# A change to a kernel

A Trainium2 kernel in Tile. Each change is traced through the code before it is run; then its result is given, and at the end why.

## The inputs

From the reference program:

~~~python
D_MODEL = 1024
BATCH = 1
SEQ = 1024
DEPTH = 2
GRID_W = 64
CTX_LEN = 256
EPS = 1e-6
POOL_GROUPS = 4
POOL_WINDOWS = (2, 4, 8, 16)
POOL_WIDTH = D_MODEL // 4
POOL_GROUP_DIM = POOL_WIDTH // POOL_GROUPS
HEAD_DIM = 128
N_Q_HEADS = (D_MODEL - POOL_WIDTH) // HEAD_DIM
N_KV_HEADS = 2
ATT_WIDTH = N_Q_HEADS * HEAD_DIM
KV_WIDTH = N_KV_HEADS * HEAD_DIM
Q_BLOCK = 128
ROPE_THETA = 10000.0
ROPE_FREQS = HEAD_DIM // 4
EVEN_SPLITS = (POOL_WIDTH, 2 * POOL_WIDTH, 2 * POOL_WIDTH + ATT_WIDTH,
               2 * POOL_WIDTH + ATT_WIDTH + KV_WIDTH, 2 * POOL_WIDTH + ATT_WIDTH + 2 * KV_WIDTH)
EVEN_IN = 2 * POOL_WIDTH + 2 * ATT_WIDTH + 2 * KV_WIDTH
EVEN_MIX = POOL_WIDTH + ATT_WIDTH
HY_ORDER = 2
HY_WIDTH = 3 * D_MODEL // 4
HY_EMB = 33
HY_BANDS = (HY_EMB - 1) // 2
HY_HIDDEN = 64
HY_DECAY_TARGET = 1e-2
HY_FAST_DECAY = 0.3
HY_SLOW_DECAY = 1.5
FN_WIDTH = D_MODEL - HY_WIDTH
ODD_IN = (HY_ORDER + 2) * HY_WIDTH + 2 * FN_WIDTH
ODD_MIX = HY_WIDTH + FN_WIDTH
def setup_inputs(seed=0):
    out = dict(first_inputs(seed))
    for name, value in second_inputs(seed + 1).items():
        if name != "x":
            out[name + "_2"] = value
    return out
def setup_inputs(seed=0):
    import zlib
    import numpy as np
    out = dict(_drawn_inputs(seed))
    spreads = {}
    factors = {'ctx': 8.0,
     'c_ctx': 5.512,
     'b_mod': 5.807,
     'norm_g': 2.7,
     'pool_scale': 5.599,
     'q_norm_g': 8.0,
     'k_norm_g': 8.0,
     'hy_conv_b': 8.0,
     'hy_b1': 7.104,
     'hy_b2': 5.239,
     'hy_freq': 8.0,
     'ssm_a_re_2': 200.0,
     'ssm_a_im_2': 28.344,
     'ssm_log_dt_2': 30.288,
     'ssm_b_re_2': 39.384,
     'ssm_b_im_2': 39.648,
     'ssm_c_re_2': 39.376,
     'ssm_c_im_2': 39.736}
    for name, (base, spread) in spreads.items():
        noise = np.random.default_rng([zlib.crc32(name.encode()), seed]).standard_normal(out[name].shape)
        drawn = base * np.exp(spread * noise) if base else spread * noise
        out[name] = jnp.asarray(drawn.astype(out[name].dtype))
    for name, factor in factors.items():
        out[name] = (out[name] * factor).astype(out[name].dtype)
    return out
~~~

## The kernel

This version passes the check below. Parts that the changes do not touch are left out, as marked.

~~~python
import math
from contextlib import ExitStack
import numpy as np
import concourse.bass as bass
import concourse.tile as tile
from concourse import mybir
from concourse.masks import make_identity
F32 = mybir.dt.float32
F32R = mybir.dt.float32r
AF = mybir.ActivationFunctionType
ALU = mybir.AluOpType
AX = mybir.AxisListType
PSUM = bass.MemoryType.PSUM
DRAM = bass.MemoryType.DRAM
P = 128
D = 1024
KT = D // P
L = 1024
HB = 512
CTX = 256
NT = 40
NS = 5
EPS = 1e-6
LN_EPS = 1e-5
ALPHA = 4 ** 0.25
FFN_KT = 22
FFN_CHUNKS = ((0, 6), (6, 12), (12, 17), (17, 22))
HALVES = (slice(0, HB), slice(HB, 2 * HB))
VECS = (("norm_g", 16), ("b_mod", 48), ("q_norm_g", 1), ("k_norm_g", 1), ("pool_scale", 2),
        ("hy_conv_w", 54), ("hy_conv_b", 18), ("final_g", 8), ("ssm_d_2", 8),
        ("ln_mix_g_2", 16), ("ln_mix_b_2", 16), ("ln_ffn_g_2", 16), ("ln_ffn_b_2", 16), ("cond", 16))
VOFF = {}
_o = 0
for _n, _w in VECS:
    VOFF[_n] = _o
    _o += _w
NVEC = _o
def weave(a, b, nb):
    done = 0.0
    for _ in a:
        done += nb
        while done >= 1.0:
            done -= 1.0
            if next(b, b) is b:
                break
    for _ in b:
        pass
class Core:
    def __init__(self, tc, ctx, d):
        self.tc, self.nc, self.d = tc, tc.nc, d
        nc = self.nc
        self.pool = ctx.enter_context(tc.tile_pool(name="sb", bufs=1))
        self.psum = ctx.enter_context(tc.tile_pool(name="ps", bufs=1, space=PSUM))
        self.dram = ctx.enter_context(tc.tile_pool(name="dr", bufs=1, space=DRAM))
        self.ident = self.c("ident", [P, P])
        make_identity(nc, self.ident)
        self.inv = self.c("inv", [P, 4])
        nc.gpsimd.memset(self.inv[:, 0:1], 1.0 / D)
        nc.gpsimd.memset(self.inv[:, 1:2], 1.0 / P)
        nc.gpsimd.memset(self.inv[:, 2:3], 1.0)
        nc.gpsimd.memset(self.inv[:, 3:4], 0.0)
        self.mhalf = self.c("mhalf", [P, 8])
        nc.gpsimd.memset(self.mhalf, -0.5)
        self.vec = self.c("vec", [P, NVEC])
        nc.sync.dma_start(self.vec, d["vecs"])
        self.bg = iter(())
    def tick(self, n=1):
        for _ in range(n):
            next(self.bg, None)
    def c(self, name, shape, dt=F32):
        return self.pool.tile(list(shape), dt, name=name, tag="c_" + name, bufs=1)
    def t(self, name, shape=(P, L), dt=F32):
        return self.pool.tile(list(shape), dt, name=name, tag="t", bufs=NT)
    def tr(self, name, shape=(P, L)):
        return self.t(name, shape, F32R)
    def s(self, name, shape, tag, bufs, dt=F32):
        return self.pool.tile(list(shape), dt, name=name, tag=tag, bufs=bufs)
    def scr(self, name, shape, dt=F32):
        return self.dram.tile(list(shape), dt, name=name, tag="d_" + name, bufs=1)
    def psB(self, name="pB", shape=(P, L)):
        return self.psum.tile(list(shape), F32, name=name, tag="B", bufs=2)
    def psb(self, name="pb", shape=(P, HB)):
        return self.psum.tile(list(shape), F32, name=name, tag="b", bufs=4)
    def v(self, name, i=0, n=1):
        o = VOFF[name] + i
        return self.vec[:, o:o + n]
    def weights(self, src, shape):
        nc = self.nc
        wt = self.s("wt", shape, "wt", 2)
        nc.sync.dma_start(wt, src)
        wh = self.s("wh", shape, "wh", 2, F32R)
        wl = self.s("wl", shape, "wl", 2, F32R)
        nc.scalar.copy(wh, wt)
        nc.vector.tensor_tensor(wl, wt, wh.bitcast(F32), op=ALU.subtract)
        return wh, wl
    def mm3(self, ps, lh, ll, rh, rl, first, last):
        mm = self.nc.tensor.matmul
        mm(ps, lh, rh, start=first, stop=False)
        mm(ps, lh, rl, start=False, stop=False)
        mm(ps, ll, rh, start=False, stop=last)
    def gemm(self, ps, w, acts, cols, order=None):
        wh, wl = w
        order = order or range(len(acts))
        for i, k in enumerate(order):
            h, l = acts[k]
            self.mm3(ps, wh[:, k], wl[:, k], h[:, cols], l[:, cols], i == 0, i == len(order) - 1)
    def split(self, src, h, l):
        self.nc.scalar.copy(h, src)
        self.nc.vector.tensor_tensor(l, src, h.bitcast(F32), op=ALU.subtract)
    def colsum(self, ps, acc, n, which, col0=0):
        for j in range(n):
            self.nc.tensor.matmul(ps[:, col0 + j:col0 + j + 1], acc[:, j * P:(j + 1) * P],
                                  self.inv[:, which:which + 1], start=True, stop=True)
    def rsqrt(self, var, n, eps):
        nc = self.nc
        v = self.s("rs_v", [P, 8], "rs_v", 4)
        r = self.s("rs_r", [P, 8], "rs_r", 4)
        nc.vector.tensor_scalar(v[:, :n], var, eps, None, op0=ALU.add)
        nc.gpsimd.tensor_tensor(r[:, :n], v[:, :n], self.mhalf[:, :n], op=ALU.pow)
        return r
    def bcast(self, ps, col, n):
        for j in range(n):
            self.nc.tensor.matmul(ps[:, j * P:(j + 1) * P], col[:, j:j + 1].to_broadcast([P, P]),
                                  self.ident, start=True, stop=True)
    def sq_acc(self, x, acc, first, n=HB):
        nc = self.nc
        if first:
            nc.scalar.activation(acc, x, AF.Square)
        else:
            q = self.s("sq", [P, HB], "s2", NS)
            nc.scalar.activation(q[:, :n], x, AF.Square)
            nc.vector.tensor_tensor(acc, acc, q[:, :n], op=ALU.add)
    def rms_half(self, xs, acc, hv, gain, shift, outs, n=HB):
        nc = self.nc
        m = n // P
        pc = self.psb("pc")
        self.colsum(pc, acc, m, 0)
        r = self.rsqrt(pc[:, :m], m, EPS)
        pr = self.psb("pr")
        self.bcast(pr, r, m)
        for k in range(KT):
            t = self.s("nt", [P, HB], "s2", NS)
            nc.vector.scalar_tensor_tensor(t[:, :n], xs[k][:, hv], gain[:, k:k + 1], pr[:, :n],
                                           op0=ALU.mult, op1=ALU.mult)
            h, l = outs[k]
            nc.scalar.activation(h[:, hv], t[:, :n], AF.Identity, bias=shift[:, k:k + 1])
            nc.vector.scalar_tensor_tensor(l[:, hv], t[:, :n], shift[:, k:k + 1], h[:, hv].bitcast(F32),
                                           op0=ALU.add, op1=ALU.subtract)
    def modulation0(self):
        nc, d = self.nc, self.d
        self.silu_c = self.c("silu_c", [P, 16])
        nc.scalar.activation(self.silu_c, self.v("cond", 0, 16), AF.Silu)
        mod = self.c("mod0", [P, 16, 2])
        pr = [self.psB("pmr") for _ in range(2)]
        for k in range(KT):
# ... lines 156 to 163 left out
        for c in range(2):
            nc.scalar.copy(rows[c][:2], pr[c][:2])
            for m in range(KT):
                o = 16 * c + 2 * m
                nc.tensor.matmul(pm[:, o:o + 2], rows[c][:2, m * P:(m + 1) * P], self.ident[:2, :2],
                                 start=True, stop=True)
        nc.vector.tensor_tensor(mod, pm[:, :32].rearrange("p (m c) -> p m c", c=2),
                                self.v("b_mod", 0, 16).unsqueeze(2).to_broadcast([P, 16, 2]), op=ALU.add)
        self.gain0 = self.c("gain0", [P, 2, KT])
        self.shift0 = self.c("shift0", [P, 2, KT])
        for c in range(2):
            nc.vector.scalar_tensor_tensor(self.gain0[:, c], mod[:, 8:16, c], 1.0, self.v("norm_g", 0, 8),
                                           op0=ALU.add, op1=ALU.mult)
            nc.vector.tensor_copy(self.shift0[:, c], mod[:, 0:8, c])
    def mod_cols(self, src, th, b0, out):
        nc = self.nc
        acc = self.t("macc")
        for k in range(KT):
            w = self.t("wm1")
            nc.sync.dma_start(w, src[k, th])
            c = self.silu_c[:, 2 * k:2 * k + 1]
            if k == 0:
                nc.vector.tensor_scalar(acc, w, c, None, op0=ALU.mult)
            else:
                nc.vector.scalar_tensor_tensor(acc, w, c, acc, op0=ALU.mult, op1=ALU.add)
            if k < KT - 1:
                yield
        pm = self.psb("pm1")
        self.colsum(pm, acc, 8, 2)
        nc.vector.tensor_tensor(out, pm[:, :8], self.v("b_mod", b0, 8), op=ALU.add)
        yield
    def load_consts(self):
        nc, d = self.nc, self.d
        self.rotT = self.c("rotT", [P, P])
        nc.sync.dma_start(self.rotT, d["rot_t"])
        self.poolc = self.c("poolc", [P, 34])
        nc.sync.dma_start(self.poolc, d["pool_c"])
        self.poolw = self.c("poolw", [P, 2, P])
        nc.sync.dma_start(self.poolw, d["pool_w"])
        self.hyw = self.c("hyw", [P, 3, 18])
        self.hyb = self.c("hyb", [P, 18])
        nc.vector.tensor_copy(self.hyw, self.v("hy_conv_w", 0, 54).rearrange("p (a b) -> p a b", a=3))
        nc.vector.tensor_copy(self.hyb, self.v("hy_conv_b", 0, 18))
    def panel(self, src, acts, name="pB", w=None):
        w = w or self.weights(src, [P, KT, P])
        pB = self.psB(name)
        for hv in HALVES:
            self.gemm(pB[:, hv], w, acts, hv)
        return pB
    def ev_norm(self):
        nc, d = self.nc, self.d
        self.tick(1)
        self.modulation0()
        xs = []
# ... lines 218 to 229 left out
        for k in range(KT):
            self.sq_acc(xc[k // 4][:, k % 4], cacc, k == 0, CTX)
        self.tick(5)
        hs = [(self.tr("hh"), self.tr("hl")) for _ in range(KT)]
        for hv in HALVES:
# ... lines 235 to 241 left out
    def pool_mix(self, i, pv, sg):
        nc = self.nc
        W = L + 16
# ... lines 245 to 250 left out
        add = lambda o, x, y: nc.vector.tensor_tensor(o, x, y, op=ALU.add)
# ... lines 252 to 276 left out
    def rope(self, qg, out):
        nc = self.nc
        rt = self.t("rt")
        for hv in HALVES:
            pr = self.psb("prot")
            nc.tensor.matmul(pr, self.rotT, qg[:, hv], start=True, stop=True)
            nc.vector.tensor_tensor(rt[:, hv], pr, self.rp_s[:, hv], op=ALU.mult)
        nc.vector.tensor_tensor(out, qg, self.rp_c, op=ALU.mult)
        nc.vector.tensor_tensor(out, out, rt, op=ALU.add)
    def head_scale(self, src, n, which):
        nc = self.nc
        sq = self.t("hsq")
        nc.scalar.activation(sq[:, :n], src, AF.Square)
        pc = self.psb("pcq")
        self.colsum(pc, sq, n // P, which)
        return self.rsqrt(pc[:, :n // P], n // P, EPS)
    def ev_in(self, hs, hc):
# ... lines 294 to 306 left out
        for h in range(6):
            pg = pg2[h] if h < 2 else self.panel(wsrc[14 + h], hs, "pbg")
            sg = self.t("bg")
            nc.scalar.activation(sg, pg, AF.Silu)
            nc.gpsimd.dma_start(self.bg_d[h], sg)
            self.tick(6)
        scls = []
        for h in range(6):
# ... lines 315 to 325 left out
            nc.gpsimd.dma_start(self.q_d[h, 1], ql.bitcast(F32))
            self.tick(8)
        ks = []
        kc = self.tr("kc", (P, 2, 2, CTX))
        for kv in range(2):
# ... lines 331 to 352 left out
            ks.append((kh, kl, kc[:, kv, 0], kc[:, kv, 1]))
            self.tick(8)
        vH = [self.tr("vH", (P, 4, CTX)) for _ in range(2)]
        vL = [self.tr("vL", (P, 4, CTX)) for _ in range(2)]
        vC = self.tr("vC", (P, 2, 2, CTX))
        ws = [self.weights(d["w_ev_v"][i], [P, 4, CTX]) for i in range(2)]
        for j in (4, 0, 1, 2, 3):
# ... lines 360 to 372 left out
            else:
                self.split(pv, vC[:, 0], vC[:, 1])
            self.tick(3)
        for i in range(2):
            pa = self.panel(wsrc[i], hs, "pav")
# ... lines 378 to 382 left out
    def ev_attn(self, ks, vs, scls):
# ... lines 384 to 387 left out
        def head(h):
            qh, ql = self.tr("qh"), self.tr("ql")
            nc.sync.dma_start(qh.bitcast(F32), self.q_d[h, 0])
            nc.sync.dma_start(ql.bitcast(F32), self.q_d[h, 1])
            bg = self.t("bgl")
            nc.sync.dma_start(bg, self.bg_d[h])
            heads[h] = qh, ql, scls[h], bg
        def scores(h, pr, es):
            qh, ql, scl, _ = heads[h]
# ... lines 397 to 407 left out
                st = self.s("st", [P, 8], "st", 6)
                sq = scl[:, qt:qt + 1]
                nc.vector.tensor_reduce(st[:, 1:2], pc[:, cc], axis=AX.X, op=ALU.max)
                nc.vector.tensor_reduce(st[:, 0:1], ps, axis=AX.X, op=ALU.max)
                nc.vector.tensor_scalar(st[:, 3:4], st[:, 0:1], st[:, 1:2], -1.0, op0=ALU.max, op1=ALU.mult)
                nc.vector.tensor_tensor(st[:, 3:4], st[:, 3:4], sq, op=ALU.mult)
                em = self.t("em")
                ec = self.s("ec", [P, CTX], "s1", 5)
                nc.scalar.activation(em, ps, AF.Exp, bias=st[:, 3:4], scale=sq, accum_out=st[:, 4:5])
                nc.scalar.activation(ec, pc[:, cc], AF.Exp, bias=st[:, 3:4], scale=sq, accum_out=st[:, 5:6])
                nc.vector.tensor_tensor(st[:, 6:7], st[:, 4:5], st[:, 5:6], op=ALU.add)
                nc.vector.reciprocal(st[:, 7:8], st[:, 6:7])
                nc.scalar.activation(em, em, AF.Copy, scale=st[:, 7:8])
                nc.vector.tensor_scalar(ec, ec, st[:, 7:8], None, op0=ALU.mult)
                es.append((ec, em))
                yield
        def output(h, pr, es):
            dc = slice((h // 3) * P, (h // 3 + 1) * P)
            pts = {}
            def weights_t(g):
                pt = self.psb("pt")
                for j in range(2):
                    kt = 2 * g + j
                    for i in range(2):
                        ec, em = es[i]
                        src = ec[:, kt * P:(kt + 1) * P] if kt < 2 else em[:, (kt - 2) * P:(kt - 1) * P]
                        o = (2 * j + i) * P
                        nc.tensor.transpose(pt[:, o:o + P], src, self.ident)
                pT = self.tr("pT", (P, 2, HB))
                self.split(pt, pT[:, 0], pT[:, 1])
                pts[g] = pT
            def product(g):
                pT = pts.pop(g)
                for j in range(2):
                    kt = 2 * g + j
                    if kt < 2:
                        vh, vl = vC[:, 0, kt, dc], vC[:, 1, kt, dc]
                    else:
                        tt = kt - 2
                        vh, vl = vH[tt // 4][:, tt % 4, dc], vL[tt // 4][:, tt % 4, dc]
                    c2 = slice(j * CTX, (j + 1) * CTX)
                    self.mm3(po[:, :CTX], vh, vl, pT[:, 0, c2], pT[:, 1, c2], kt == 0, kt == 9)
            weights_t(0)
            weights_t(1)
            yield
            po = self.psb("po")
            product(0)
            weights_t(2)
            yield
            product(1)
            yield
            weights_t(3)
            product(2)
            weights_t(4)
            product(3)
            yield
            product(4)
            cs = slice(pr * CTX, (pr + 1) * CTX)
            bg = heads[h][3]
            if h < 3:
                nc.vector.tensor_tensor(y[2 + h][:, cs], po[:, :CTX], bg[:, cs], op=ALU.mult)
                if pr == 3:
                    nc.gpsimd.dma_start(self.y_d[2 + h], y[2 + h])
            else:
                yo = self.s("yo", [P, CTX], "s1", 5)
                nc.vector.tensor_tensor(yo, po[:, :CTX], bg[:, cs], op=ALU.mult)
                self.split(yo, y[2 + h][0][:, cs], y[2 + h][1][:, cs])
        units = [(h, pr) for h in range(6) for pr in range(4)]
        head(0)
        es = []
        for _ in scores(*units[0], es):
            pass
        for n, (h, pr) in enumerate(units):
            if pr == 0:
                y[2 + h] = self.t("yf") if h < 3 else (self.tr("yh"), self.tr("yl"))
            if pr == 2 and h < 5:
                head(h + 1)
            nxt = []
            sc = scores(*units[n + 1], nxt) if n + 1 < len(units) else iter(())
            o = output(h, pr, es)
            next(o)
            next(sc, None)
            next(o)
            next(sc, None)
            next(o)
            next(sc, None)
            next(o)
            next(sc, None)
            next(o, None)
            es = nxt
            next(self.mod1, None)
            if n % 2:
                next(self.mod1, None)
            self.tick(1)
        for i in range(5):
            t = self.t("yr")
            nc.sync.dma_start(t, self.y_d[i])
            y[i] = self.tr("yh"), self.tr("yl")
            self.split(t, *y[i])
        return y
    def out_proj(self, wsrc, acts, evac, order=None, ticks=0):
        for hv in HALVES:
            for m in range(KT):
                w = self.weights(wsrc[m], [P, KT, P])
                pb = self.psb("pout")
                self.gemm(pb, w, acts, hv, order)
                evac(m, hv, pb)
                self.tick(ticks)
    def ev_out(self, y, x1_d):
        nc, d = self.nc, self.d
        xs = [self.t("x1") for _ in range(KT)]
        acc = self.t("acc1")
        def evac(m, hv, pb):
            xr = self.s("xr", [P, HB], "s2", NS)
            nc.gpsimd.dma_start(xr, d["x_t"][m][:, hv])
            nc.vector.scalar_tensor_tensor(xs[m][:, hv], pb, self.gate0[:, m:m + 1], xr, op0=ALU.mult, op1=ALU.add)
            nc.gpsimd.dma_start(x1_d[m][:, hv], xs[m][:, hv])
            self.sq_acc(xs[m][:, hv], acc[:, hv], m == 0)
        self.out_proj(d["w_evo"], y, evac, (5, 6, 7, 0, 1, 2, 3, 4), 1)
        return xs, acc
    def hy_filters(self):
        nc, d = self.nc, self.d
        emb = self.t("emb")
        nc.sync.dma_start(emb[:33], d["hy_emb"])
        w1 = self.s("hw1", [33, 64], "s1", 5)
        nc.sync.dma_start(w1, d["hy_w1"][0])
        w2 = self.s("hw2", [P, 64], "s1", 5)
        hv3 = self.c("hv3", [P, 3])
        for r in (slice(0, 64), slice(64, P)):
            nc.sync.dma_start(w2[r], d["hy_w2"][0])
            nc.sync.dma_start(hv3[r], d["hy_v"])
        yield
        ts, stt = nc.vector.tensor_scalar, nc.vector.scalar_tensor_tensor
        magic = 12582912.0
        c1, c2 = 6.28125, 0.0019350051879882812
        c3 = 2 * math.pi - c1 - c2
        pi = 3.1415925
        src = None
        for li in range(2):
            a, y = self.s("ha", [P, HB], "s2", NS), self.s("hn", [P, HB], "s2", NS)
            pb = self.psb("ph")
            for i, hv in enumerate(HALVES):
                r = slice(64 * i, 64 * i + 64)
                if li == 0:
                    nc.tensor.matmul(pb[r], w1, emb[:33, hv], start=True, stop=True)
                else:
                    nc.tensor.matmul(pb[r], w2[r], src[r], start=True, stop=True)
            ts(a, pb, hv3[:, li:li + 1], hv3[:, 2:3], op0=ALU.add, op1=ALU.mult)
            ts(y, a, 1.0 / (2 * math.pi), magic, op0=ALU.mult, op1=ALU.add)
            ts(y, y, magic, None, op0=ALU.subtract)
            for c in (c1, c2, c3):
                stt(a, y, -c, a, op0=ALU.mult, op1=ALU.add)
            ts(a, a, pi, -pi, op0=ALU.min, op1=ALU.max)
            src = self.s("hd", [P, HB], "s2", NS)
            nc.scalar.activation(src, a, AF.Sin)
            yield
        hl = self.tr("hsl", (P, 2, HB))
        self.split(src, hl[:, 0], hl[:, 1])
        hs = self.tr("hs", (P, 2, HB))
        for i in range(2):
            for part in range(2):
                nc.gpsimd.dma_start(hs[64 * part:64 * part + 64, i].bitcast(F32),
                                    hl[64 * i:64 * i + 64, part].bitcast(F32))
        self.hs2 = hs.rearrange("p a b -> p (a b)")
        yield
    def evac(self, pb):
        t = self.s("ev", [P, HB], "s2", NS)
        self.nc.scalar.copy(t, pb)
        return t
    def cpair(self, out, a, b, sg):
        tt = self.nc.vector.tensor_tensor
        o = out.rearrange("p x c n -> p (x c) n")
        ends, mid = o[:, 0::3], o[:, 2:0:-1]
        bs = b[:, ::-1]
        tt(ends if sg > 0 else mid, a, bs, op=ALU.subtract)
        tt(mid if sg > 0 else ends, a, bs, op=ALU.add)
    def dft8(self, x, sg, sl):
        nc = self.nc
        tt, stt = nc.vector.tensor_tensor, nc.vector.scalar_tensor_tensor
        sh = (P, 4, 2, P)
        r = math.sqrt(0.5)
        S, Dd = self.t("fS", sh), self.t("fD", sh)
        for j in range(2):
            a, b = x(j)
# ... lines 592 to 594 left out
        TU = self.t("fT", sh)
        tt(TU[:, 0:2], S[:, 0:2], S[:, 2:4], op=ALU.add)
        tt(TU[:, 2:4], S[:, 0:2], S[:, 2:4], op=ALU.subtract)
        X = self.t("fX", sh)
# ... lines 599 to 602 left out
        Q = self.s("fQ", [P, 2, 2, P], "s2", NS)
        tt(Q[:, 0], Dd[:, 1], Dd[:, 3], op=ALU.subtract)
        tt(Q[:, 1], Dd[:, 1], Dd[:, 3], op=ALU.add)
        A = self.t("fA", sh)
        self.cpair(A[:, 0:2], Dd[:, 0], Dd[:, 2], sg)
        self.cpair(A[:, 2:4], Q[:, 0], Q[:, 1], sg)
        X = self.t("fX", sh)
        stt(X[:, 0:2], A[:, 2:4], r, A[:, 0:2], op0=ALU.mult, op1=ALU.add)
        stt(X[:, 2:4], A[:, 2:4], -r, A[:, 0:2], op0=ALU.mult, op1=ALU.add)
        yield 1, X
    T2 = ((0, 4, 2, 6), (1, 7, 5, 3))
    POS = {t: 4 * i + j for i, o in enumerate(T2) for j, t in enumerate(o)}
    def dft_tables(self, names):
        for n in names:
            self.dft[n] = self.t(n, (P, 8, P))
            self.nc.sync.dma_start(self.dft[n], self.d["dft_" + n])
    def hy_prep(self):
        nc, d = self.nc, self.d
        self.khat = self.scr("khat", [3, 2, 2, 2, P, 4, 2, P])
        yield from self.hy_filters()
        self.dft = {}
        self.dft_tables(("fcos", "fnsin", "fsin"))
        for g in range(3):
            w = self.t("w3")
            nc.sync.dma_start(w[:64], d["hy_w3"][:, g])
            w3 = self.tr("w3h"), self.tr("w3l")
            self.split(w[:64], w3[0][:64], w3[1][:64])
            nc.gpsimd.dma_start(w3[0][64:].bitcast(F32), w3[0][:64].bitcast(F32))
            dec = [self.t("dec", (P, 4, CTX)) for _ in range(2)]
            for i in range(2):
                nc.sync.dma_start(dec[i], d["hy_decay"][g][:, 4 * i:4 * i + 4])
            yield
            for o in range(2):
                skip = self.s("skip", [1, CTX], "s1", 5)
                nc.sync.dma_start(skip, d["hy_skip"][:, o, g * CTX:(g + 1) * CTX])
                for ct in range(2):
                    yield from self.hy_spectrum(g, o, ct, w3, dec, skip[:, ct * P:(ct + 1) * P])
    def hy_spectrum(self, g, o, ct, w3, dec, skip):
        nc = self.nc
        v = nc.vector
        tt = v.tensor_tensor
        mm = nc.tensor.matmul
        hsr = self.hs2.rearrange("p (a b) -> p b a", b=8)
        cs = slice((2 * o + ct) * CTX, (2 * o + ct + 1) * CTX)
        hk = [self.t("hk", (P, 4, 2, P)) for _ in range(2)]
        h = lambda n: hk[n // 4][:, n % 4]
        acc = self.s("hacc", [P, HB], "s2", NS)
        for n in range(0, 8, 2):
            pb = self.psb("pf")
            for i in range(2):
                ob = pb[:, i * CTX:(i + 1) * CTX]
                mm(ob, hsr[:, n + i], w3[0][:, cs], start=True, stop=False)
                mm(ob, hsr[:64, n + i], w3[1][:64, cs], start=False, stop=True)
            hv = hk[n // 4][:, n % 4:n % 4 + 2]
            dc = dec[n // 4][:, n % 4:n % 4 + 2, ct * P:(ct + 1) * P].unsqueeze(2).to_broadcast([P, 2, 2, P])
            tt(hv, pb.rearrange("p (n d c) -> p n d c", n=2, d=2), dc, op=ALU.mult)
            ab = acc if n == 0 else self.s("hab", [P, HB], "s2", NS)
            nc.scalar.activation(ab, hv.rearrange("p n d c -> p (n d c)"), AF.Abs)
            if n:
                tt(acc, acc, ab, op=ALU.add)
            yield
        l1 = self.psb("pl1")
        for j in range(4):
            mm(l1[:, 0:1], acc[:, j * P:(j + 1) * P], self.inv[:, 2:3], start=j == 0, stop=j == 3)
        rn = self.s("rn", [P, 2], "st", 6)
        v.tensor_scalar(rn[:, 1:2], l1[:, 0:1], EPS, None, op0=ALU.add)
        v.reciprocal(rn[:, 0:1], rn[:, 1:2])
        col = 6 + 6 * o + 2 * g + ct
        v.tensor_scalar(self.hyw[:, :, col], self.hyw[:, :, col], rn[:, 0:1], None, op0=ALU.mult)
        tt(self.hyb[:, col:col + 1], self.hyb[:, col:col + 1], rn[:, 0:1], op=ALU.mult)
        pr = self.psb("pl1r")
        mm(pr[:1, :P], rn[:, 1:2], self.ident, start=True, stop=True)
        row = self.s("hrow", [1, P], "s1", 5)
        tt(row, pr[:1, :P], skip, op=ALU.mult)
        tt(hk[0][:1, 0, 0], hk[0][:1, 0, 0], row, op=ALU.add)
        v.memset(hk[0][:1, 0, 1], 0.0)
        yield
        fc, fn, fs = self.dft["fcos"], self.dft["fnsin"], self.dft["fsin"]
        def x(j):
            out = []
            for base in (2 * j, 2 * j + 4):
                pb = self.psb("pk")
                p4 = pb.rearrange("p (n c k) -> p n c k", n=2, c=2)
                for i in range(2):
                    m = base + i
                    w = (8 - m) % 8
                    for c, (t0, t1) in enumerate(((fc, fc), (fn, fs))):
                        mm(p4[:, i, c], t0[:, m], h(m)[:, 0], start=True, stop=False)
                        mm(p4[:, i, c], t1[:, w], h(w)[:, 1], start=False, stop=True)
                out.append(p4)
            ev = self.evac(out[1].rearrange("p n c k -> p (n c k)"))
            return out[0], ev.rearrange("p (n c k) -> p n c k", n=2, c=2)
        for r in self.dft8(x, -1, (slice(0, 2), slice(2, 4))):
            if r is not None:
                nc.gpsimd.dma_start(self.khat[g, ct, o, r[0]], r[1])
            yield
    def od_norm(self, xs, acc):
        hs = [(self.tr("hh"), self.tr("hl")) for _ in range(KT)]
        for hv in HALVES:
            self.rms_half(xs, acc[:, hv], hv, self.gain1, self.shift1, hs)
        return hs
    def modulation1(self):
        d = self.d
        self.gate0 = self.c("gate0", [P, KT])
        yield from self.mod_cols(d["w_mod0"], 2, 16, self.gate0)
        mod = self.c("mod1", [P, 24])
        for th in range(3):
            yield from self.mod_cols(d["w_mod1"], th, 24 + 8 * th, mod[:, 8 * th:8 * th + 8])
        self.gain1 = self.c("gain1", [P, KT])
        self.nc.vector.scalar_tensor_tensor(self.gain1, mod[:, 8:16], 1.0, self.v("norm_g", 8, 8),
                                            op0=ALU.add, op1=ALU.mult)
        self.shift1, self.gate1 = mod[:, 0:8], mod[:, 16:24]
    def conv3(self, ti, pu):
        nc = self.nc
        c0 = self.t("cv")
        nc.scalar.activation(c0, pu, AF.Identity, bias=self.hyb[:, ti:ti + 1], scale=self.hyw[:, 1, ti:ti + 1])
        stt = nc.vector.scalar_tensor_tensor
        stt(c0[:, 1:], pu[:, :L - 1], self.hyw[:, 0, ti:ti + 1], c0[:, 1:], op0=ALU.mult, op1=ALU.add)
        stt(c0[:, :L - 1], pu[:, 1:], self.hyw[:, 2, ti:ti + 1], c0[:, :L - 1], op0=ALU.mult, op1=ALU.add)
        return c0
    def hy_panels(self, c, hs):
        nc = self.nc
        w = self.d["w_od"]
        nat = self.nat[c] = []
        for part in range(3):
            ti = 6 * part + c
            c0 = self.conv3(ti, self.panel(w[ti], hs, "pu"))
            cr = c0.rearrange("p (a b) -> p b a", b=8)
            n = self.t("nat", (P, 8, P))
            for i, order in enumerate(self.T2):
                pb = self.psb("ptn")
                for j, t2 in enumerate(order):
                    nc.tensor.transpose(pb[:, j * P:(j + 1) * P], cr[:, t2], self.ident)
                nc.scalar.copy(n[:, 4 * i:4 * i + 4], pb.rearrange("p (a b) -> p a b", a=4))
            nat.append(n)
            yield
        pg = self.panel(w[18 + c], hs, "phg")
        sg = self.t("hsg")
        nc.scalar.activation(sg, pg, AF.Silu)
        nat.append(sg)
        yield
    def hy_conv(self, c, y):
        nc = self.nc
        g, ct = divmod(c, 2)
        v = nc.vector
        tt = v.tensor_tensor
        mm = nc.tensor.matmul
        fc, fn, ic, isn = (self.dft[n] for n in ("fcos", "fnsin", "icos", "insin"))
        nat = self.nat.pop(c)
        for o in range(2):
            z = nat[o]
            kh = [self.t("kh", (P, 4, 2, P)) for _ in range(2)]
            for i in range(2):
                nc.sync.dma_start(kh[i], self.khat[g, ct, o, i])
            def x(j):
                out = []
                for base in (2 * j, 2 * j + 4):
                    pb = self.psb("pz")
                    p4 = pb.rearrange("p (n c k) -> p n c k", n=2, c=2)
                    for i in range(2):
                        m = base + i
                        mm(p4[:, i, 0], fc[:, m], z[:, self.POS[m]], start=True, stop=True)
                        mm(p4[:, i, 1], fn[:, m], z[:, self.POS[m]], start=True, stop=True)
                    out.append(p4)
                ev = self.evac(out[1].rearrange("p n c k -> p (n c k)"))
                return out[0], ev.rearrange("p (n c k) -> p n c k", n=2, c=2)
            Y = []
            for r in self.dft8(x, -1, (slice(0, 2), slice(2, 4))):
                if r is not None:
                    i, X = r
                    kb = lambda q: kh[i][:, :, q:q + 1].to_broadcast([P, 4, 2, P])
                    m2 = self.t("m2", (P, 4, 2, P))
                    tt(m2, X, kb(1), op=ALU.mult)
                    tt(X, X, kb(0), op=ALU.mult)
                    tt(X[:, :, 0], X[:, :, 0], m2[:, :, 1], op=ALU.subtract)
                    tt(X[:, :, 1], X[:, :, 1], m2[:, :, 0], op=ALU.add)
                    Y.append(X)
                yield
            def xi(j):
                q = Y[j]
                return (q[:, 0::3], q[:, 2:0:-1]) if j else (q[:, 0::2], q[:, 1::2])
            for r in self.dft8(xi, 1, (slice(0, 4, 2), slice(1, 4, 2))):
                if r is not None:
                    i, B = r
                    pb = self.psb("py")
                    for j, t2 in enumerate(self.T2[i]):
                        cs = slice(j * P, (j + 1) * P)
                        mm(pb[:, cs], ic[:, t2], B[:, j, 0], start=True, stop=False)
                        mm(pb[:, cs], isn[:, t2], B[:, j, 1], start=False, stop=True)
                    dst = nat[o + 1][:, 4 * i:4 * i + 4]
                    tt(dst, dst, pb.rearrange("p (a b) -> p a b", a=4), op=ALU.mult)
                yield
        z, sg = nat[2], nat[3]
        sr = sg.rearrange("p (a b) -> p b a", b=8)
        for i in range(2):
            pb = self.psb("ptb")
            for j in range(4):
                nc.tensor.transpose(pb[:, j * P:(j + 1) * P], z[:, self.POS[2 * j + i]], self.ident)
            tt(sr[:, i::2], sr[:, i::2], pb.rearrange("p (a b) -> p a b", a=4), op=ALU.mult)
        if c < 4:
            nc.gpsimd.dma_start(self.y_d[c], sg)
        else:
# ... lines 805 to 870 left out
    def od_mix(self, hs):
# ... lines 872 to 877 left out
        for _ in self.hy_panels(0, hs):
            self.tick(3)
        for c in range(6):
            if c < 5:
# ... lines 882 to 890 left out
    def od_out(self, y, x1_d):
        nc, d = self.nc, self.d
        xs = [self.t("x2") for _ in range(KT)]
        acc = self.t("acc2")
        def evac(m, hv, pb):
            xr = self.s("xr", [P, HB], "s2", NS)
            nc.gpsimd.dma_start(xr, x1_d[m][:, hv])
            nc.vector.scalar_tensor_tensor(xs[m][:, hv], pb, self.gate1[:, m:m + 1], xr, op0=ALU.mult, op1=ALU.add)
            self.sq_acc(xs[m][:, hv], acc[:, hv], m == 0)
        self.out_proj(d["w_odo"], y, evac, (0, 1, 2, 3, 4, 6, 7, 5), 1)
        return xs, acc
    def cmul(self, o_re, o_im, a_re, a_im, b_re, b_im, tmp, conj=False):
        tt = self.nc.vector.tensor_tensor
        tt(o_re, a_re, b_re, op=ALU.mult)
        tt(tmp, a_im, b_im, op=ALU.mult)
        tt(o_re, o_re, tmp, op=ALU.add if conj else ALU.subtract)
        tt(o_im, a_im, b_re, op=ALU.mult)
        tt(tmp, a_re, b_im, op=ALU.mult)
        tt(o_im, o_im, tmp, op=ALU.subtract if conj else ALU.add)
    def s5_prep(self):
        nc, d = self.nc, self.d
        v = nc.vector
        ts, tt, stt = v.tensor_scalar, v.tensor_tensor, v.scalar_tensor_tensor
        ws = self.t("s5ws", (P, 32, 32))
        slot = iter(range(32))
        new = lambda: ws[:, next(slot)]
        prm = self.t("s5prm", (P, 3, 32))
        nc.sync.dma_start(prm, d["s5_a"])
# ... lines 919 to 922 left out
        def horner(r, cs, out):
            ts(out, r, cs[0], None, op0=ALU.mult)
            for c in cs[1:]:
                stt(out, out, c, r, op0=ALU.add, op1=ALU.mult)
        k0, r0, p0 = new(), new(), new()
        ki = self.s("s5ki", [P, 32], "st32", 1, mybir.dt.int32)
        def exp(x, out):
            ts(r0, x, -87.0, 88.0, op0=ALU.max, op1=ALU.min)
            ts(k0, r0, math.log2(math.e), magic, op0=ALU.mult, op1=ALU.add)
            ts(k0, k0, magic, None, op0=ALU.subtract)
            stt(r0, k0, -0.693359375, r0, op0=ALU.mult, op1=ALU.add)
            stt(r0, k0, 2.12194440e-4, r0, op0=ALU.mult, op1=ALU.add)
            horner(r0, [1.0 / math.factorial(n) for n in range(7, 0, -1)], p0)
            ts(p0, p0, 1.0, None, op0=ALU.add)
            ts(ki, k0, 127.0, 8388608.0, op0=ALU.add, op1=ALU.mult)
            tt(out, p0, ki.bitcast(F32), op=ALU.mult)
# ... lines 939 to 1008 left out
        def sqr(o_re, o_im, x_re, x_im):
            tt(tmp, x_re, x_re, op=ALU.mult)
            tt(a, x_im, x_im, op=ALU.mult)
            tt(b, x_re, x_im, op=ALU.mult)
            tt(o_re, tmp, a, op=ALU.subtract)
            ts(o_im, b, 2.0, None, op0=ALU.mult)
# ... lines 1015 to 1026 left out
        for q in range(8):
            yield from self.s5_batch_prep(q)
    def s5_batch_prep(self, q):
        nc, d = self.nc, self.d
# ... lines 1031 to 1034 left out
        T = [self.t("s5T", (P, 4, 8, 16)) for _ in range(2)]
# ... lines 1036 to 1043 left out
        E = self.t("s5E", (P, 8, 2, 64))
# ... lines 1045 to 1052 left out
        for j in range(4):
            o = pg[:, j * 32:(j + 1) * 32]
            nc.tensor.matmul(o, T[0][:, j].rearrange("p t h -> p (t h)"), cbk[:, 0, j], start=True, stop=False)
            nc.tensor.matmul(o, T[1][:, j].rearrange("p t h -> p (t h)"), cbk[:, 2, j], start=False, stop=True)
        G = self.s("s5G", [P, P], "s1", 5)
        nc.scalar.copy(G, pg[:, :P])
# ... lines 1059 to 1107 left out
    def s5_main(self):
# ... lines 1109 to 1112 left out
        def load(b):
            ts = {}
            for n, sh, src in (("U", (P, 8, P), self.xg_d[b].rearrange("t h g c -> (t h) g c")),
                               ("E", (P, 8, 2, 64), self.e_d[b]), ("ph", (P, 2, 4, P), self.p_d[b]),
                               ("D", (P, 8, P), self.m_d[b]), ("Co", (P, 2, 4, P), self.c_d[b])):
                ts[n] = self.t("s5" + n, sh)
                nc.sync.dma_start(ts[n], src)
            st[b] = ts
        def states(b):
# ... lines 1122 to 1136 left out
            S = self.t("s5S", (P, 2, 4, P))
# ... lines 1138 to 1142 left out
        def outputs(b):
            ts = st[b]
            U, Dm, Co, S = ts["U"], ts["D"], ts["Co"], ts["S"]
            Y = self.t("s5Y", (P, 8, P))
            for hb in range(2):
                py = self.psb("py5")
                for j in range(4):
                    g = 2 * j + hb
                    o = py[:, j * P:(j + 1) * P]
                    r = slice(hb * 64, hb * 64 + 64)
                    nc.tensor.matmul(o, Dm[:, g], U[:, g], start=True, stop=False)
                    nc.tensor.matmul(o, Co[r, 0, j], S[r, 0, j], start=False, stop=False)
                    nc.tensor.matmul(o, Co[r, 1, j], S[r, 1, j], start=False, stop=True)
                nc.scalar.copy(Y[:, hb::2], py.rearrange("p (g c) -> p g c", g=4))
            nc.sync.dma_start(y_d[b].rearrange("t h g c -> (t h) g c"), Y)
# ... lines 1158 to 1187 left out
    def s5_glu(self, hs):
# ... lines 1189 to 1199 left out
        return zs
    def mix_out(self, wsrc, acts, res_d, perm=False):
        nc = self.nc
        xs = [self.t("r") for _ in range(KT)]
# ... lines 1204 to 1219 left out
    def stats(self, m, hv, xs, s1, s2):
        tt = self.nc.vector.tensor_tensor
        self.sq_acc(xs[m][:, hv], s2[:, hv], m == 0)
        if m == 1:
            tt(s1[:, hv], xs[0][:, hv], xs[1][:, hv], op=ALU.add)
        elif m > 1:
            tt(s1[:, hv], s1[:, hv], xs[m][:, hv], op=ALU.add)
# ... lines 1227 to 1245 left out
    def ln_split(self, st, g, b, keep, res_d=None):
# ... lines 1247 to 1252 left out
        for hv in HALVES:
            def emit(k, t, bk):
                h, l = hs[k]
                nc.scalar.activation(h[:, hv], t, AF.Identity, bias=bk)
                nc.vector.scalar_tensor_tensor(l[:, hv], t, bk, h[:, hv].bitcast(F32),
                                               op0=ALU.add, op1=ALU.subtract)
                if keep:
                    nc.scalar.activation(acc[k][:, hv], t, AF.Identity, bias=ab[:, k:k + 1], scale=ALPHA)
                if res_d is not None:
                    o = self.s("lo", [P, HB], "s2", NS)
                    nc.scalar.activation(o, t, AF.Identity, bias=bk)
                    nc.gpsimd.dma_start(res_d[k * P:(k + 1) * P, hv], o)
# ... lines 1265 to 1311 left out
    def sb_q(self, i, hs):
        nc = self.nc
        pq = self.panel(self.d["w_sbq"][i], hs, "psq")
        qh, ql = self.tr("sqh"), self.tr("sql")
        nc.scalar.activation(qh, pq, AF.Copy, scale=0.125)
        nc.vector.scalar_tensor_tensor(ql, pq, 0.125, qh.bitcast(F32), op0=ALU.mult, op1=ALU.subtract)
        q2 = [self.tr("q2") for _ in range(2)]
        for e in range(2):
            own = slice(64 * e, 64 * e + 64)
            for r in (slice(0, 64), slice(64, 128)):
                nc.sync.dma_start(q2[e][r].bitcast(F32), qh[own].bitcast(F32))
        return q2, ql
    def sb_k(self, i, hs):
        nc = self.nc
        pk = self.panel(self.d["w_sbq"][8 + i], hs, "psk")
        kh, kl = self.tr("skh"), self.tr("skl")
        self.split(pk, kh, kl)
        k2 = [self.tr("k2") for _ in range(2)]
        for e in range(2):
            own, oth = slice(64 * e, 64 * e + 64), slice(64 - 64 * e, 128 - 64 * e)
            nc.sync.dma_start(k2[e][own].bitcast(F32), kh[own].bitcast(F32))
            nc.sync.dma_start(k2[e][oth].bitcast(F32), kl[own].bitcast(F32))
        return k2
    def sb_weights(self, qk, e, j):
# ... lines 1336 to 1338 left out
        W = []
        for qt in (2 * j, 2 * j + 1):
# ... lines 1341 to 1344 left out
            for c0, c1 in ch:
                ks = slice(qt * P + c0, qt * P + c1)
                nc.tensor.matmul(ps[:, c0:c1], q2[e][:, qc], k2[e][:, ks], start=True, stop=False)
                if c0 == 0:
                    nc.tensor.matmul(ps[:, :P], self.identr, self.sbmask, start=False, stop=False)
            for c0, c1 in ch:
                ks = slice(qt * P + c0, qt * P + c1)
                nc.tensor.matmul(ps[:, c0:c1], ql[own, qc], k2[e][own, ks], start=False, stop=True)
            if n <= HB:
                t = self.t("sbb", (P, 2, HB))
# ... lines 1355 to 1364 left out
    def sb_out(self, i, e, j, W, vt, yo):
# ... lines 1366 to 1373 left out
        for b0 in range(0, len(blocks), 4):
# ... lines 1375 to 1382 left out
            s = 0
            while s < len(bl):
                kt = bl[s][0]
                last = kt == q0
                cs = slice(s * P, (s + (1 if last else 2)) * P)
                vv = vt[kt // 2][:, kt % 2, hd].rearrange("p a b -> p (a b)")
                o = po[:, :P] if last else po[:, :CTX]
                nc.tensor.matmul(o, vv, wT[:, 0, cs], start=first, stop=False)
                nc.tensor.matmul(o, vv, wT[:, 1, cs], start=False, stop=last)
                first = False
                s += 1 if last else 2
        qs = slice(q0 * P, q0 * P + CTX)
# ... lines 1395 to 1397 left out
    def sb_mix(self, hs):
# ... lines 1399 to 1409 left out
        W = self.sb_weights(qk[0], 0, 0)
        yo = None
        for n, (i, e, j) in enumerate(units):
# ... lines 1413 to 1427 left out
            W = Wn
# ... lines 1429 to 1439 left out
    def final_ln(self, st, g, b, out):
        nc = self.nc
        for hv in HALVES:
            def emit(k, t, bk):
                o = self.s("fo", [P, HB], "s2", NS)
                nc.scalar.activation(o, t, AF.Identity, bias=bk)
                nc.sync.dma_start(out[k * P:(k + 1) * P, hv], o)
            self.ln_half(st, hv, g, b, emit)
    def block2(self, out):
# ... lines 1449 to 1455 left out
        h2_d = self.scr("h2_d", [D, L])
        hs, _ = self.ln_split(st, v("ln_ffn_g_2", 0), v("ln_ffn_b_2", 0), False, h2_d)
        ys = self.sb_mix(hs)
        st = self.mix_out(d["w_sbo"], ys, h2_d)
# ... lines 1460 to 1462 left out
def panels(w):
    k, n = w.shape
    return np.ascontiguousarray(w.reshape(k // P, P, n // P, P).transpose(2, 1, 0, 3))
def cols(a):
    return np.asarray(a).reshape(-1, P).T
def host(inp):
# ... lines 1469 to 1478 left out
    cond = np.stack([cols(f["c"][0]), cols(f["c_ctx"])], axis=2).reshape(P, 16)
    src = dict(norm_g=cols(f["norm_g"]), b_mod=cols(f["b_mod"]), q_norm_g=cols(f["q_norm_g"]),
               k_norm_g=cols(f["k_norm_g"]), pool_scale=cols(f["pool_scale"]),
               hy_conv_w=cols(f["hy_conv_w"]), hy_conv_b=cols(f["hy_conv_b"]), final_g=cols(f["final_g"]),
               ssm_d_2=cols(f["ssm_d_2"]), ln_mix_g_2=cols(f["ln_mix_g_2"]), ln_mix_b_2=cols(f["ln_mix_b_2"]),
               ln_ffn_g_2=cols(f["ln_ffn_g_2"]), ln_ffn_b_2=cols(f["ln_ffn_b_2"]), cond=cond)
    a["vecs"] = np.concatenate([src[n] for n, _ in VECS], axis=1)
    rot = np.zeros((P, P), np.float32)
    for ax in range(2):
        for i in range(32):
            rot[ax * 64 + i, ax * 64 + 32 + i] = -1.0
            rot[ax * 64 + 32 + i, ax * 64 + i] = 1.0
    a["rot_t"] = rot.T
    t = np.arange(L)
    inv = np.float32(10000.0) ** (-np.arange(32, dtype=np.float32) / np.float32(32))
    rp = np.zeros((2, P, L), np.float32)
    for ax, idx in ((0, t // 64), (1, t % 64)):
        ang = (idx.astype(np.float32)[None, :] * inv[:, None]).astype(np.float64)
        for hf in range(2):
            sl = slice(ax * 64 + hf * 32, ax * 64 + hf * 32 + 32)
            rp[0, sl], rp[1, sl] = np.cos(ang), np.sin(ang)
    a["rope"] = rp
    pc = np.zeros((P, 34), np.float32)
    for g, w in enumerate((2, 4, 8, 16)):
        i, r = g // 2, slice((g % 2) * 64, (g % 2) * 64 + 64)
        pc[r, i] = 1.0 / w
        cnt = np.clip(t + w // 2, 0, L) - np.clip(t - w // 2, 0, L)
        pc[r, 2 + 16 * i:10 + 16 * i] = 1.0 / cnt[:8]
        pc[r, 10 + 16 * i:18 + 16 * i] = 1.0 / cnt[-8:]
    a["pool_c"] = pc
    pw = np.zeros((P, 2, P), np.float32)
    for g in range(4):
        i, r = g // 2, slice((g % 2) * 64, (g % 2) * 64 + 64)
        pw[r, i, r] = f["pool_w"][0, g]
    a["pool_w"] = pw
    a["w_od"] = panels(f["od_w_in"][0])
    a["w_odo"] = panels(f["od_w_out"][0])
    f32 = np.float32
    lin = np.linspace(0.0, 1.0, L, dtype=f32)
    wv = f32(2.0 * math.pi) * np.arange(L, dtype=f32) / f32(L)
    fv = np.linspace(1e-4, 15, 16, dtype=f32)
    ang = (fv[:, None] * wv[None, :]).astype(np.float64)
    a["hy_emb"] = np.concatenate([lin[None], np.cos(ang), -np.sin(ang)], axis=0)
    a["hy_w1"], a["hy_w2"], a["hy_skip"] = f["hy_w1"], f["hy_w2"], f["hy_skip"]
    a["hy_v"] = np.stack([f["hy_b1"][0], f["hy_b2"][0], f["hy_freq"][0]], axis=1)
    a["hy_w3"] = f["hy_w3"][0].reshape(64, 2, 2, 3, 2, 128).transpose(0, 3, 1, 4, 2, 5).reshape(64, 3, 1024)
    dl = np.linspace(math.log(1e-2) / 1.5, math.log(1e-2) / 0.3, 768, dtype=f32)
    dec = np.exp((-lin[:, None] * np.abs(dl)[None, :]).astype(np.float64))
    a["hy_decay"] = dec.reshape(P, 8, 3, 256).transpose(2, 0, 1, 3)
    n1, n2, k1 = np.arange(P)[:, None, None], np.arange(8)[None, :, None], np.arange(P)[None, None, :]
    ph = 2 * math.pi * (((8 * n1 + n2) * (4 * k1 + 1)) % 4096) / 4096
    a["dft_fcos"], a["dft_fsin"], a["dft_fnsin"] = np.cos(ph), np.sin(ph), -np.sin(ph)
    a["dft_icos"] = np.cos(ph).transpose(2, 1, 0) / 1024
    a["dft_insin"] = -np.sin(ph).transpose(2, 1, 0) / 1024
    a["fn_w"] = f["fn_w"][0].reshape(2, P, 256).transpose(1, 0, 2)
    pd = 2 * math.pi * ((np.arange(256)[:, None] * np.arange(256)[None, :]) % 256) / 256
    a["fn_cd"] = np.concatenate([np.cos(pd), np.sin(pd)], axis=1).reshape(2, P, 512).transpose(1, 0, 2)
    pt = 2 * math.pi * ((np.arange(L)[:, None] * np.arange(HB)[None, :]) % L) / L
    a["fn_cs"] = np.stack([np.cos(pt), np.sin(pt)], axis=1).reshape(8, P, 2, HB) / 512
    a["alt_c"] = (1.0 - 2.0 * (np.arange(P) % 2))[:, None] / 512
    pair = lambda x: x.reshape(32, P, *x.shape[2:]).swapaxes(0, 1)
    g2 = lambda n: f[n + "_2"][0]
    a["s5_a"] = np.stack([pair(g2("ssm_a_re")), pair(g2("ssm_a_im")),
                          pair(np.repeat(g2("ssm_log_dt")[:, None], 64, axis=1))], axis=1)
    a["s5_b"] = np.stack([pair(g2("ssm_b_re")), pair(g2("ssm_b_im"))], axis=1)
    cs = [g2(n).transpose(0, 2, 1) for n in ("ssm_c_re", "ssm_c_im")]
    a["s5_c"] = np.stack([pair(c) for c in cs], axis=1)
    cb = np.zeros((2, 32, 2, 64, 2, 16), np.float32)
    for c in range(2):
        for e in range(2):
            cb[c, :, e, :, e, :] = cs[c].reshape(32, 2, 64, 16)[:, e]
    a["s5_cb"] = cb.reshape(2, 32, P, 32).transpose(2, 0, 1, 3)
    a["w_glu"] = panels(g2("ssm_w_glu"))
    a["w_s5o"] = panels(g2("ssm_w_out"))
    for i in range(2):
        a[f"w_gu{i}"] = panels(f["ffn_w_gu_2"][i])
        a[f"w_dn{i}"] = panels(f["ffn_w_down_2"][i])
    qkv = g2("sb_w_qkv")
    a["w_sbq"] = panels(qkv[:, :2 * D])
    a["w_sbv"] = qkv[:, 2 * D:].reshape(2, 4, P, 4, 256).transpose(3, 0, 2, 1, 4)
    a["w_sbo"] = panels(g2("sb_w_o"))
    r = np.arange(P)
    a["sb_mask"] = np.where(r[None, :] <= r[:, None], -1e30, 0.0)
    return {k: np.ascontiguousarray(v, dtype=np.float32) for k, v in a.items()}
def build(tc, d, out):
    with ExitStack() as ctx:
        K = Core(tc, ctx, d)
        K.load_consts()
        K.bg = K.hy_prep()
        hs, hc = K.ev_norm()
        ks, vs, scls = K.ev_in(hs, hc)
        for _ in K.bg:
            pass
        K.bg = K.s5_prep()
        K.mod1 = K.modulation1()
        y = K.ev_attn(ks, vs, scls)
        for _ in K.mod1:
            pass
        x1_d = K.scr("x1_d", [KT, P, L])
        xs, acc = K.ev_out(y, x1_d)
        hs = K.od_norm(xs, acc)
        y = K.od_mix(hs)
        xs, acc = K.od_out(y, x1_d)
        K.final_norm(xs, acc)
        for _ in K.bg:
            pass
        K.block2(out)
def kernel(**inputs):
    import concourse.bacc as _bacc
    from concourse.bass_utils import run_bass_kernel_spmd as _run
    arrays = host(inputs)
    nc = _bacc.Bacc("TRN2", target_bir_lowering=False, num_devices=1)
    d = {n: nc.dram_tensor(n, a.shape, F32, kind="ExternalInput").ap() for n, a in arrays.items()}
    out = nc.dram_tensor("out", (D, L), F32, kind="ExternalOutput").ap()
    with tile.TileContext(nc, auto_bufs=True) as tc:
        build(tc, d, out)
    r = _run(nc, [arrays], core_ids=[0])
    return np.ascontiguousarray(r.results[0]["out"][:, ::-1].T)[None]
~~~

## The check

Each version is built for the chip and then run in the instruction-level simulator with its race detector on. The run must end, and the outputs must be finite and agree with the reference within bounds. A version can fail by a data race, a semaphore race, a deadlock, NaN or inf, wrong values, a read of memory that it has not written, or a refusal by the build. The simulator fills memory that was never written with NaN and refuses most reads of bytes that still belong to an earlier tile. Tile gives a tile its slot at its first write; tiles of one tag take their slots in the order in which the code first writes them, while other ready work may be reordered; a deadlock over slots is found when the kernel is built.

## Change 1, to the kernel above

~~~diff
--- before.py
+++ after.py
@@ -1,5 +1,6 @@
 import math
 from contextlib import ExitStack
+from itertools import chain
 import numpy as np
 import concourse.bass as bass
 import concourse.tile as tile
@@ -495,10 +496,8 @@
             next(sc, None)
             next(o, None)
             es = nxt
-            next(self.mod1, None)
-            if n % 2:
-                next(self.mod1, None)
-            self.tick(1)
+            if n % 3 == 0:
+                self.tick(1)
         for i in range(5):
             t = self.t("yr")
             nc.sync.dma_start(t, self.y_d[i])
@@ -706,12 +705,13 @@
         self.gate0 = self.c("gate0", [P, KT])
         yield from self.mod_cols(d["w_mod0"], 2, 16, self.gate0)
         mod = self.c("mod1", [P, 24])
+        self.gain1 = self.c("gain1", [P, KT])
+        self.shift1, self.gate1 = mod[:, 0:8], mod[:, 16:24]
         for th in range(3):
             yield from self.mod_cols(d["w_mod1"], th, 24 + 8 * th, mod[:, 8 * th:8 * th + 8])
-        self.gain1 = self.c("gain1", [P, KT])
-        self.nc.vector.scalar_tensor_tensor(self.gain1, mod[:, 8:16], 1.0, self.v("norm_g", 8, 8),
-                                            op0=ALU.add, op1=ALU.mult)
-        self.shift1, self.gate1 = mod[:, 0:8], mod[:, 16:24]
+            if th == 1:
+                self.nc.vector.scalar_tensor_tensor(self.gain1, mod[:, 8:16], 1.0, self.v("norm_g", 8, 8),
+                                                    op0=ALU.add, op1=ALU.mult)
     def conv3(self, ti, pu):
         nc = self.nc
         c0 = self.t("cv")
@@ -1569,11 +1569,8 @@
         ks, vs, scls = K.ev_in(hs, hc)
         for _ in K.bg:
             pass
-        K.bg = K.s5_prep()
-        K.mod1 = K.modulation1()
+        K.bg = chain(K.modulation1(), K.s5_prep())
         y = K.ev_attn(ks, vs, scls)
-        for _ in K.mod1:
-            pass
         x1_d = K.scr("x1_d", [KT, P, L])
         xs, acc = K.ev_out(y, x1_d)
         hs = K.od_norm(xs, acc)
~~~

### Trace

1. The hunks in the diff's order.
 - Hunk 1 imports `chain` from itertools.
 - Hunk 2 (ev_attn) removes `next(self.mod1, None)` and the second one under `if n % 2`. `self.tick(1)` moves under `if n % 3 == 0`.
 - Hunk 3 (modulation1) moves the `self.gain1` tile call and the `self.shift1, self.gate1` views in front of the `th` loop. The instruction that writes gain1 moves inside the loop, after `yield from self.mod_cols(...)`, under `if th == 1`. It touches tags c_gain1 and c_mod1.
 - Hunk 4 (build) sets `K.bg = chain(K.modulation1(), K.s5_prep())`, drops `K.mod1`, and drops the loop that drained mod1 before ev_out.

2. Import and names. `chain` is used once, in build, and `tick` does `next(self.bg, None)`, which works on a chain object. `self.mod1` was read only by the two removed `next` calls in the printed code, and its drain went with them. No printed reader of mod1 remains.

3. What one advance of modulation1 does. The first `next` runs `self.gate0 = self.c(...)`, enters mod_cols, allocates `macc`, loads `wm1` for k=0, issues the `tensor_scalar` and yields. `if k < KT - 1: yield` with KT=8 yields for k=0..6, which is 7 yields. The eighth advance runs k=7, then `colsum`, then the add of b_mod into `out`, and stops at the last `yield` of mod_cols. One mod_cols is therefore exactly 8 advances, and on the eighth the caller has not resumed.
 - Advances 1..8: gate0, written in advance 8.
 - Advances 9..16: th=0. Advance 9 first makes mod1, gain1 and the shift1/gate1 views, and advance 16 writes mod[:, 0:8].
 - Advances 17..24: th=1, with mod[:, 8:16] written in advance 24.
 - Advance 25: returns from mod_cols, issues the gain1 `scalar_tensor_tensor`, then starts th=2.
 - Advances 25..32: th=2, with mod[:, 16:24] written in advance 32.

4. How many advances ev_attn gives. `units` has 6*4 = 24 entries. `n % 3 == 0` holds at n = 0, 3, 6, ..., 21, eight times. First trip n=0 gives advance 1, a middle trip n=12 gives advance 5, n=21 gives advance 8, and n=22 and 23 give none. Lines 384 to 387 and 397 to 407 of ev_attn are left out. The printed lines around them show setup and the score computation, and no tick appears in any printed part other than the changed one.

5. Is gate0 ready for ev_out? Its evac reads `self.gate0[:, m:m + 1]`. Advance 8 at n=21 has issued `nc.vector.tensor_tensor(out, pm[:, :8], ...)` into gate0. The first evac call comes later in program order, so Tile sees a write followed by a read and inserts the dependency. The attribute exists from advance 1. This read is closed, with no spare tick.

6. How many advances ev_out gives. The call is `self.out_proj(d["w_evo"], y, evac, (5, 6, 7, 0, 1, 2, 3, 4), 1)`, so order is the tuple and ticks is 1. out_proj loops over 2 halves and KT=8 panels, and each trip ends with `self.tick(ticks)`. That is 16 advances: trip 1 is advance 9, trip 8 is advance 16, and trip 16 is advance 24. All of ev_out and out_proj is printed, and neither has another tick.

7. Is shift1 ready for od_norm? od_norm calls `self.rms_half(xs, acc[:, hv], hv, self.gain1, self.shift1, hs)`. shift1 is mod[:, 0:8], filled in advance 16. It is ready in program order.

8. Is gain1 ready for od_norm? The total at the end of ev_out is 8 + 16 = 24. By step 3, advance 24 writes mod[:, 8:16] and stops at the trailing `yield` inside mod_cols. The statement `if th == 1: self.nc.vector.scalar_tensor_tensor(self.gain1, ...)` stands behind that yield and needs advance 25. Could anything advance once more before the read? build goes straight from `xs, acc = K.ev_out(y, x1_d)` to `hs = K.od_norm(xs, acc)`. od_norm and rms_half are printed whole, with colsum, rsqrt and bcast, and none of them ticks. The old drain `for _ in K.mod1: pass` is gone.

9. What the read meets. In rms_half, `nc.vector.scalar_tensor_tensor(t[:, :n], xs[k][:, hv], gain[:, k:k + 1], pr[:, :n], ...)` reads gain1 for all k, in both halves. The attribute is present, because advance 9 ran `self.c("gain1", [P, KT])`, so Python raises nothing. The tile itself has had no write. Its tag c_gain1 has one buffer and is not shared. The first write comes only at the first `self.tick(3)` of od_mix, or an earlier tick in its left-out lines, in any case after the read is traced. Reordering cannot help: Tile follows program order per tile, and a read followed by a write becomes a write-after-read edge, which keeps the write behind.

10. Is the count robust against off-by-one? Bg at the start of ev_attn is a fresh chain, since build assigns it after `for _ in K.bg: pass` has finished the previous generator, so no advance is lost or gained. Creating `K.modulation1()` runs none of its body. The old code gave 24 + 12 = 36 advances and then drained, so it had slack that this version lacks.

11. gate1 for od_out. It needs advance 32, which is eight more. `for _ in self.hy_panels(0, hs): self.tick(3)` yields four times (three parts and the gate), which is 12 advances and reaches 36. It is ready before od_out.

12. Slots of tag "t" in ev_out. The tiles are y as 8 pairs (16), xs 8, acc 1, macc 1 and a few wm1, which stay below NT=40. s5_prep now begins in od_mix, after the modulation's end. Its residency there depends on left-out lines of od_mix and s5_prep, so this place stays undecided. The later drain after final_norm still finishes s5_prep before block2.

13. Legality of the moved instruction. The gain1 `scalar_tensor_tensor` has the same operands as before, all in SBUF at start partition 0, so the quadrant warning for two SBUF inputs of a Vector instruction does not apply.

14. Weighing. Gain1 is read one advance before its only write, on every schedule, because the order is fixed when the kernel is traced. The possible slot trouble in od_mix is unproven and lies later. The forecast is a read of a never-written tile in od_norm. Should the read be allowed through, it would carry NaN, but the unwritten read is met first. The remaining doubt is a tick hidden in the left-out lines of ev_attn.

Verdict before the run: it reads memory that it has not written, or goes out of bounds (chance of passing: 5 in 100).

### Result

The version read memory that it had not written, or went out of bounds.

~~~text
RuntimeError: Attempt to read data for sbuf tensor gain1_6746 (id: 867) accessed memory that's potentially conflicting with
  - poolw_81 (line 72, 
~~~

## Trying a fix

Steps 8 and 9 found it: `gain1_6746` (id 867) is the unwritten tile; `poolw_81` with its line 72 names a conflicting tile, and the message is cut there. The repair must supply advance 25 before `od_norm`; build places it after both users of gate0's ticks.

~~~diff
--- before.py
+++ after.py
@@ -1574,4 +1574,5 @@
         x1_d = K.scr("x1_d", [KT, P, L])
         xs, acc = K.ev_out(y, x1_d)
+        K.tick(1)
         hs = K.od_norm(xs, acc)
         y = K.od_mix(hs)
~~~

Advance 25 resumes behind the th=1 yield and writes gain1, then opens th=2 with one macc and one wm1. With 8 xs, acc and 16 hs tiles that makes 27 of tag t, below 40. gate1 still needs advance 32, which `od_mix` supplies. The remaining risk is that `s5_prep` now runs wholly from `od_mix` on, where left-out lines may hold more slots than before. Chance of passing: 77 in 100.

The patched version passed the check.

The run confirms that a 25th advance before `od_norm` removes the unwritten read, and that the slots suffice; it was not run on a chip. This is a cure: the gain1 write now precedes its read in program order. It gives up a little of the deferral, since th=2 opens before `od_norm`. "both users of gate0's ticks" is false: gate0 is read by `evac` in `ev_out`, while the ticks come from `ev_attn` and `out_proj`.

## Why change 1 failed

The rule is the check's: a tile gets its slot at its first write, and most reads of bytes that still belong to an earlier tile are refused. Before the change, the drain `for _ in K.mod1: pass` protected the read, whatever number of advances the loop in ev_attn had given. A chip would be harmed (not run): the code puts the write after the read, so the norm would scale by whatever bytes lie at gain1's address.

The trace in hindsight. The forecast was right. Step 8 decided it, and its count holds, as do 36 advances for the old loop, 32 for gate1, and four yields of hy_panels giving 12 more.

One clause is not borne out. Step 14 says of the read that "it would carry NaN"; the message instead speaks of a conflict with another tile, so foreign bytes are likely, and NaN is not shown.

The result settles the doubt about a hidden tick in ev_attn's left-out lines: none supplied the missing advance. Step 4 rested on those lines and said so. Step 12 left slots in od_mix open; the patched version shows that the later s5_prep work builds and runs in the simulator.

To carry over. When a background generator's final drain is replaced by counted ticks, count the advances to each result's write, including the resume after the nested generator's last yield, and compare them with the ticks traced before its first read.
